# Two-layer trunk with forgetting attention, S5 state-space mixing and feed-forward blocks

A Trainium2 kernel in Tile, and a series of changes to it. Each change is traced through the code, then its result is given.

The kernel runs 1024 tokens of width 1024 through a forgetting-attention layer and an S5 layer, each followed by a feed-forward block whose products are cut into a Strassen-like scheme. Operands are split into a high and a low part, so that three matmuls on TensorE stand for one fp32 product in the PSUM tile `ps`. SBUF working tiles come from `Rings`: a ring name gives the next page number, and each page is a tag with one slot, so a new tile waits until the earlier tile on that page has had its last access. Weights stream in plan order through `_load`, `_cut` and `take`, while generators such as `s5_params`, `s5_rot` and `s5_in` are advanced by `next` beside the main loops. Dependences between tiles, including the DRAM tiles such as `rot_d`, follow the order in which the code issues the accesses.

## The inputs

The reference program's inputs, by name, type and shape:

~~~text
x: float32 [1, 1024, 1024]
fox_w_in: float32 [1, 1024, 4112]
fox_b_f: float32 [1, 16]
fox_q_gain: float32 [1, 64]
fox_k_gain: float32 [1, 64]
fox_w_out: float32 [1, 1024, 1024]
s5_w_in: float32 [1, 1024, 1024]
s5_log_dt: float32 [1, 64]
s5_lam_re: float32 [1, 64, 64]
s5_lam_im: float32 [1, 64, 64]
s5_b_re: float32 [1, 64, 64, 16]
s5_b_im: float32 [1, 64, 64, 16]
s5_c_re: float32 [1, 64, 16, 64]
s5_c_im: float32 [1, 64, 16, 64]
s5_d: float32 [1, 1024]
s5_w_glu: float32 [1, 1024, 1024]
s5_w_out: float32 [1, 1024, 1024]
mix_pre_gain: float32 [2, 1024]
mix_post_gain: float32 [2, 1024]
ffn_pre_gain: float32 [2, 1024]
ffn_post_gain: float32 [2, 1024]
ffn_w_gate: float32 [2, 1024, 2816]
ffn_w_up: float32 [2, 1024, 2816]
ffn_w_down: float32 [2, 2816, 1024]
~~~

## The kernel

This version passes the check below. Parts that the changes do not touch are left out, as marked.

~~~python
import math
from contextlib import ExitStack, nullcontext
import concourse.bass as bass
import concourse.tile as tile
from concourse import mybir
from concourse.masks import make_identity
from concourse._compat import with_exitstack
F32 = mybir.dt.float32
F32R = mybir.dt.float32r
AF = mybir.ActivationFunctionType
ALU = mybir.AluOpType
P = 128
D = 1024
NT = 8
NH = 16
HD = 64
FF = 2816
NF = FF // P
EPS = 1e-6
NEG = -1e30
NPG = 38
LNEXP = 'natural_log_exp_and_others'
MAGIC = 1.5 * 2.0 ** 23
PROJ = (0, 1)
AHEAD = 30
GP = 0
AX = 1.0
LAG = 8
PTB = (2,)
PVB = (3,)
def f32(ap):
    return ap.bitcast(F32)
class Rings:
    def __init__(self, tc, pool, n):
        self.pool, self.n, self.uid, self.r = pool, n, 0, {}
    def set(self, **rings):
        for k, v in rings.items():
            self.r[k] = [list(v), 0]
    def widen(self, ring, pg):
        l, k = self.r[ring][0], self.r[ring][1] % len(self.r[ring][0])
        self.set(**{ring: l[k:k + 1] + [pg] + l[k + 1:] + l[:k]})
    def __call__(self, ring, shape=(P, D), dt=F32):
        r = self.r[ring]
        pg = r[0][r[1] % len(r[0])]
        r[1] += 1
        self.uid += 1
        return self.pool.tile(list(shape), dt, tag=f"p{pg}", name=f"{ring}_{self.uid}")
class Half:
    def __init__(self, parts, hf):
        self.t, self.c = parts, slice(hf * 512, hf * 512 + 512)
    def __getitem__(self, i):
        return self.t[i[1] // 4][:, i[1] % 4, self.c]
class Operands:
    def __init__(self, T):
        self.T, self.F = T, {}
        self.tiles = {n: T.hp.tile([P, 2, 4, 512], F32R, tag="H", name=T.nm(n)) for n in ("B11", "B21", "B22", "T1")}
    def hold(self, n, i):
        if (n, i) not in self.F:
            self.F[n, i] = self.T.R("hold", (P, 4, 256))
        return self.F[n, i]
    def split(self, n, c, src):
        nc, t = self.T.nc, self.tiles[n]
        nc.scalar.copy(t[:, 0, :, c], src)
        nc.vector.tensor_sub(t[:, 1, :, c], src, f32(t[:, 0, :, c]))
    def put(self, xn, tb, banks):
        T, nc = self.T, self.T.nc
        V = nc.vector
# ... lines 68 to 84 left out
    def late(self, n):
        V, F = self.T.nc.vector, self.F
# ... lines 87 to 99 left out
    def __call__(self, n, k):
        t = self.tiles[n]
        if isinstance(t, list):
            return t[0][k // 2][:, k % 2], t[1][k // 2][:, k % 2]
        return t[:, 0, k], t[:, 1, k]
def weave(*streams):
    st = [[g, 0.0, max(t, 1e-6)] for g, t in streams]
    while st:
        s = min(st, key=lambda e: e[1] / e[2])
        try:
            s[1] += next(s[0])
        except StopIteration:
            st.remove(s)
def run(g):
    for _ in g:
        pass
def chain(*gs):
    for g in gs:
        yield from g
class Trunk:
    def __init__(self, ctx, tc, A, out):
        self.tc, self.nc, self.A, self.out = tc, tc.nc, A, out
        nc = self.nc
        mk = lambda name, bufs, **k: ctx.enter_context(tc.tile_pool(name=name, bufs=bufs, **k))
# ... lines 124 to 128 left out
        self.ps = mk("ps", 1, space=bass.MemoryType.PSUM).tile([P, 8 * 512], F32, name="ps")
# ... lines 130 to 136 left out
        self.ident = c.tile([P, P], F32, name="ident")
        make_identity(nc, self.ident)
        nc.scalar.preload_act_table_set("sqrt_and_others")
        self.eps = c.tile([P, 1], F32, name="eps")
        nc.vector.memset(self.eps, EPS)
        self.one = c.tile([P, 1], F32, name="one")
# ... lines 143 to 145 left out
    def nm(self, s):
        self.uid += 1
        return f"{s}{self.uid}"
    def S(self, name, shape=(P, D)):
        self.nS += 1
        return self.bank(self.slots[self.nS % len(self.slots)], 2, shape)
    def bank(self, i, n, shape):
        m = 1
        for x in shape[1:]:
            m *= x
        ps = self.ps[:, i * 512:i * 512 + m]
        if len(shape) == 3:
            ps = ps.rearrange("p (a b) -> p a b", b=shape[2])
        elif len(shape) == 4:
            ps = ps.rearrange("p (a b c) -> p a b c", b=shape[2], c=shape[3])
        return ps
    def pb(self, ring, shape=(P, 512)):
        r = self.B.setdefault(ring, [0])
        bank = ring[r[0] % len(ring)]
        r[0] += 1
        return self.bank(4 + bank, 1, shape)
    def small(self, name, shape=(P, 1)):
        return self.sm.tile(list(shape), F32, tag=name, name=self.nm(name))
    def dram(self, name, shape):
        return self.dr.tile(list(shape), F32, tag=name, name=name)
    def bcast(self, v, n, parts=P):
        return bass.AP(tensor=v.tensor, offset=v.offset, ap=[[0, parts], [1, n]])
    def plan(self, *items):
        self.W += items
    def _load(self, i):
        if i < len(self.W) and i == len(self.loaded) and self.W[i][3] in self.done:
            src, shape = self.W[i][:2]
            raw = self.R(self.W[i][5] if len(self.W[i]) > 5 else "raw", shape)
            self.sp = self.nc.sync.dma_start(raw, src)
            self.loaded.append(raw)
# ... lines 181 to 196 left out
    def split(self, h, l, src):
        with self.tc.high_priority(-100):
            self.nc.scalar.copy(h, src)
            self.lsub.tensor_sub(l, src, f32(h))
    def take(self, ahead=1):
        i = self.taken
        self.taken += 1
        for j in range(i, i + 1 + ahead):
            self._cut(j)
        return self.cut[i]
    def cols(self, W, col):
        return (W[:, col:col + P].rearrange("(k p) n -> p k n", p=P), (P, 8, P), ("wh", "wl"), None, None)
    def rows(self, W, row, rings):
        return (W[row:row + P, :], (P, D), rings, None, None)
    def mm3(self, ps, lh, ll, rh, rl, start, stop):
        mm = self.nc.tensor.matmul
        mm(ps, lh, rh, start=start, stop=False)
        mm(ps, lh, rl, start=False, stop=False)
        mm(ps, ll, rh, start=False, stop=stop)
    def fm(self, ps, w, hT, half, step=4):
        wh, wl = w
        h, l = hT[half]
        for k in range(8):
            self.mm3(ps, wh[:, k, :], wl[:, k, :], h[:, k, :], l[:, k, :], k == 0, k == 7)
            if k % step == step - 1:
                yield 0.65 * step
    def new_hT(self):
        return [tuple(self.hp.tile([P, 8, 512], F32R, tag="H", name=self.nm("hT")) for _ in range(2))
                for _ in range(2)]
    def rstd(self, src, junk, part=None, out=None):
        nc = self.nc
        V = nc.vector
# ... lines 229 to 240 left out
        return rr
    def norm(self, src, gain, out, pool=False):
        nc = self.nc
        rr = self.rstd(src, out)
# ... lines 245 to 258 left out
    def hT_dst(self, hT, tb):
        h, l = hT[tb // 4]
        c = (tb % 4) * P
        return lambda k0: (h[:, k0:k0 + 4, c:c + P], l[:, k0:k0 + 4, c:c + P])
    def gain(self, ring, v):
        g = self.R(ring)
        self.nc.sync.dma_start(g, self.bcast(v, D))
        return g
    def fox_setup(self):
        nc, A, c = self.nc, self.A, self.cst
        self.bones = c.tile([P, P], F32R, name="bones")
# ... lines 270 to 272 left out
        self.cmask = c.tile([P, P], F32, name="cmask")
# ... lines 274 to 277 left out
        for nm_, s in (("fox_q_gain", HD ** -0.5), ("fox_k_gain", 1.0)):
            t = c.tile([P, 1], F32, name=nm_ + "c")
# ... lines 280 to 285 left out
        self.bf = c.tile([NH, 1], F32, name="bf")
# ... lines 287 to 323 left out
    def qk_proj(self, w, hT, hf, st):
# ... lines 325 to 329 left out
        X, Y = st[hf] = self.R("pt", (P, 2, 512)), self.R("pt", (P, 2, 512), F32R)
# ... lines 331 to 335 left out
    def qk_norm(self, which, hf, st):
        nc = self.nc
        X, Y = st[hf]
# ... lines 339 to 365 left out
        def tr(hf):
            p2 = self.pb(self.proj, (P, 4, 2, HD))
            for i in range(4):
                tb = hf * 4 + i
                nc.tensor.transpose(p2[:, i].rearrange("p a b -> p (a b)"), vf[:, tb * P:tb * P + P], self.ident)
            nc.scalar.copy(vt[hf][:, :, :, 0:HD], p2)
            nc.vector.tensor_sub(vt[hf][:, :, :, HD:P], p2, f32(vt[hf][:, :, :, 0:HD]))
# ... lines 373 to 442 left out
        def load_bias(h):
            An[h] = self.R("An")
            nc.sync.dma_start(An[h], self.bcast(self.negc[h:h + 1, :], D))
# ... lines 446 to 519 left out
    def fox(self, hT, og_d, begin, outr):
        c = [{} for _ in range(8)]
        o = [None] * 8
        weave((self.qkv(hT, c[0], 0), 11.0), (begin, 4.0))
        self.proj = PROJ
        self.R.set(pt=list(range(25, 29)))
        att = self.attend(c, o)
        held = [next(att)]
        def until(hp):
            while held and held[0][1] <= hp:
                yield held[0][0]
                held.clear()
                for x in att:
                    held.append(x)
                    break
        for hp in range(8):
            if hp == 7:
                a, f, b = self.qkp
                pages = f + [15, 16, 29, 33] + a + b + [17, 18, 19]
                self.R.set(woh=pages[0::2], wol=pages[1::2], **outr)
            fill = [self.pre_out(4)] if hp == 7 else [self.qkv(hT, c[hp + 1], hp + 1)]
            if hp:
                fill.insert(GP, self.gate(hp - 1, o, hT, og_d))
            weave((until(hp), 28.5 * AX), (chain(*fill), 34.0 * (hp < 7) + 10.4 * (hp > 0)))
        run(self.gate(7, o, hT, og_d))
    def pre_out(self, n):
        self.wo_pre = []
        for _ in range(n):
            self.wo_pre.append(self.take())
            yield 2.0
    def out_proj(self, xload, gpost, gpre, x_d, order=range(8), ops=None):
        nc, R = self.nc, self.R
        ws = self.wo_pre
        act = self.take()
        while len(ws) < 8:
            ws.append(self.take())
        hT = ops or self.new_hT()
        g1, g2 = self.gain("gn", gpost), self.gain("gn", gpre)
        def after(tb, ps):
            x, y = R("x"), R("y")
            nc.sync.dma_start(x, xload(tb))
            self.norm(ps, g1, y)
            nc.vector.tensor_add(x, x, y)
            nc.sync.dma_start(x_d[:, tb, :], x)
            y = R("y")
            self.norm(x, g2, y)
            return y
        def turn(t, y):
            if ops:
                ops.put(y, t, (0, 1, 2, 3))
            else:
                self.to_fm(y, self.hT_dst(hT, t), (0, 1, 2, 3))
        pend = []
        for tb in order:
            sh, sl = act if tb == order[0] else self.take()
            ps = self.S("pso")
            for k in range(8):
                for c in (slice(0, 512), slice(512, 1024)):
                    self.mm3(ps[:, c], sh[:, k, :], sl[:, k, :], ws[k][0][:, c], ws[k][1][:, c], k == 0, k == 7)
                if k == 3 and pend:
                    turn(*pend.pop(0))
            pend.append((tb, after(tb, ps)))
        for x in pend:
            turn(*x)
        return hT
    def ffn_plan(self, i, g_d, extra=()):
        A = self.A
        Wg, Wu, Wd = A["ffn_w_gate"][i], A["ffn_w_up"][i], A["ffn_w_down"][i]
        n = NF // 2
        for p in range(n):
            for W in (Wg, Wu):
                for f in (p, p + n):
                    self.plan(self.cols(W, f * P)[:2] + (None, None, None))
        W2 = Wd.rearrange("(h k q) c -> k q h c", h=2, q=P)
        V, sh, lo, hi, op = self.nc.vector, (P, 2, 512), slice(0, 512), slice(512, 1024), ("wdh", "wdl")
        def rows(r):
            return (Wd[r * P:r * P + P, :], (P, D), None, None, None)
        def sums(first, second):
            def cut(raw):
                b = self.cut[-1]
                t, h, l = self.R("t"), self.R("wdh", sh, F32R), self.R("wdl", sh, F32R)
                if second:
                    V.tensor_sub(t[:, hi], b[:, hi], b[:, lo])
                    V.tensor_sub(t[:, lo], raw[:, hi], t[:, hi])
                    V.tensor_sub(t[:, hi], raw[:, lo], t[:, lo])
                else:
                    V.tensor_sub(t[:, lo], raw, b[:, hi])
                    V.tensor_sub(t[:, hi], b[:, hi], b[:, lo])
                self.split(h, l, t.rearrange("p (a c) -> p a c", a=2))
                return h, l
            return cut
        def ga(x, k0=None):
            src = g_d[x][k0].rearrange("p (a c) -> p a c", a=2) if x < 3 else g_d[3][k0:min(k0 + 2, n)].rearrange("k p c -> p k c")
            m = src.shape[1]
            self.plan((src, (P, m, 512), ("gh", "gl"), None, None, "gr"))
        for p in range(n):
            ga(0, p)
            self.plan((W2[p][:, :, lo], sh, op, None, None))
        for p in range(n):
            ga(1, p)
            self.plan(rows(p), rows(p + n)[:2] + (sums(1, 1), None, None))
        for p in range(n):
            ga(2, p)
            self.plan(rows(p), (W2[p][:, 1, hi], (P, 512), sums(1, 0), None, None), *extra[p:p + 1])
        for p in range(0, n, 2):
            ga(3, p)
            src = W2[p:min(p + 2, n), :, 1, hi].rearrange("k q c -> q k c")
            self.plan((src, (P, src.shape[1], 512), op, None, None))
    def gate_up(self, B, g_d, beside=iter(()), when=lambda p, s: False):
        nc, R = self.nc, self.R
        V = nc.vector
        n = NF // 2
        raws, S, E, Z, U = {}, {}, {}, {}, {}
        def load(p, m):
            if p < n:
                raws[p, m] = [self.take(0) for _ in range(2)]
        def split(ring, names, key, src):
# ... lines 637 to 643 left out
            for i, x in enumerate(names):
                s = slice(4 * i, 4 * i + 4)
                E[key + (x,)] = h[:, s], l[:, s]
        def e1(p, m):
            split("a", ("A11", "A12"), (p, m), raws[p, m][0])
        def sa(p, m):
            r1, r2 = raws[p, m]
            t = S[p, m] = R("S", (P, 8, P))
            V.tensor_add(t[:, 0:4], r2[:, 0:4], r2[:, 4:8])
            V.tensor_sub(t[:, 4:8], t[:, 0:4], r1[:, 0:4])
            split("a", ("S1", "S2"), (p, m), t)
        def sb(p, m):
            t, r2 = raws[p, m]
            V.tensor_sub(t[:, 0:4], t[:, 0:4], r2[:, 0:4])
            V.tensor_sub(t[:, 4:8], t[:, 4:8], S.pop((p, m))[:, 4:8])
            split("a", ("S3", "S4"), (p, m), t)
        def e4(p, m):
            split("a2", ("A22",), (p, m), raws.pop((p, m))[1][:, 4:8])
        def mm(p, m, a, b, bank, start):
            h, l = E.pop((p, m, a))
            for k in range(4):
                bh, bl = B(b, k)
                for i, (x, y) in enumerate(((h, bh), (h, bl), (l, bh))):
                    nc.tensor.matmul(bank, x[:, k], y, start=start and k == i == 0, stop=True, skip_group_check=True)
# ... lines 668 to 679 left out
        for p in range(n):
            bank = {(x, m): self.bank(i + m, 1, (P, 512)) for x, i in (("X", p % 2 * 2), ("Y", 4), ("Z", 6)) for m in (0, 1)}
            z = [[R(r) for _ in range(2)] for r in ("s", "up")]
            def silu(m, x, src=None):
                if not m:
                    nc.scalar.activation(x, x if src is None else src, AF.Silu)
            def times(i, c, by=None):
                s, u = z[0][i][:, c], z[1][i][:, c]
                V.tensor_mul(s, s, u if by is None else by)
            for s in range(14):
# ... lines 690 to 692 left out
                X, Y, Q = (bank[i, m] for i in "XYZ")
# ... lines 694 to 736 left out
                elif s == 7:
                    e4(p, 1)
                if p == 0 and s in (1, 3):
                    B.late("T3" if s == 1 else "T4")
                if when(p, s):
                    next(beside, None)
    def down(self, finish, begin=lambda tb, m: None, beside=iter(()), steps=((),) * 4, extra=0, last=3):
        nc, R = self.nc, self.R
        V = nc.vector
        n = NF // 2
        lo, hi = slice(0, 512), slice(512, 1024)
        m = {tb: R("m") for tb in (4, 5, 6, 7, 0, 1, 2, 3)}
        X, Y = ([self.bank(2 * tb + i, 1, (P, 512)) for tb in range(4)] for i in (0, 1))
        def mm(bank, g, w, j, tb, start):
            t = slice(tb * P, tb * P + P)
            for i, (x, y) in enumerate(((g[0], w[0]), (g[0], w[1]), (g[1], w[0]))):
                nc.tensor.matmul(bank, x[:, j, t], y[:, j], start=start and i == 0, stop=True, skip_group_check=True)
        for ph in range(3):
            for p in range(n):
                g = self.take()
                if ph:
                    self.take()
                w = self.take()
                for tb in range(4):
                    mm(X[tb], g, w, 0, tb, p == ph == 0)
                    mm(Y[tb], g, w, 1, tb, p == 0)
                if ph == 2 and p < extra:
                    self.take()
                if p in steps[ph]:
                    next(beside, None)
            with self.tc.high_priority(AHEAD):
                for tb in range(4):
                    a, b = m[tb], m[4 + tb]
                    if ph == 0:
                        nc.scalar.copy(a[:, lo], X[tb])
                        V.tensor_add(a[:, lo], a[:, lo], Y[tb])
                    elif ph == 1:
                        nc.scalar.copy(a[:, hi], X[tb])
                        V.tensor_copy(b[:, lo], Y[tb])
                    else:
                        nc.scalar.copy(b[:, hi], Y[tb])
                        V.tensor_add(b[:, lo], b[:, lo], X[tb])
                        V.tensor_add(b[:, hi], b[:, hi], X[tb])
        for tb in range(4, 8):
            finish(tb, m[tb])
        js = list(range((n + 1) // 2))
        for i, grp in enumerate([[j] for j in js[:-last]] + [js[-last:]]):
            ops = [(self.take(), self.take()) for j in grp]
            if i in steps[3]:
                next(beside, None)
            for tb in range(4):
                for j, (g, w) in zip(grp, ops):
                    for k in range(min(2, n - 2 * j)):
                        mm(Y[tb], g, w, k, tb, False)
                if len(grp) > 1:
                    with self.tc.high_priority(AHEAD):
                        V.tensor_add(m[tb][:, hi], m[tb][:, hi], Y[tb])
                    finish(tb, m[tb])
            if i == 0:
                for tb in range(4):
                    begin(tb, m[tb])
        run(beside)
    def exp(self, x, out, tmp):
        V = self.nc.vector
        n, r, q = tmp(), tmp(), tmp()
        V.tensor_scalar(r, x, -87.3, 88.7, op0=ALU.max, op1=ALU.min)
        V.tensor_scalar(n, r, 1.0 / math.log(2.0), MAGIC, op0=ALU.mult, op1=ALU.add)
        V.tensor_scalar_sub(n, n, MAGIC)
        V.tensor_scalar(n, n, -126.0, 127.0, op0=ALU.max, op1=ALU.min)
        hi = 0.693359375
        V.scalar_tensor_tensor(r, n, -hi, r, op0=ALU.mult, op1=ALU.add)
        V.scalar_tensor_tensor(r, n, hi - math.log(2.0), r, op0=ALU.mult, op1=ALU.add)
        V.tensor_scalar_mul(q, r, 1.0 / 5040)
        for k in (720, 120, 24, 6, 2, 1):
            V.scalar_tensor_tensor(q, q, 1.0 / k, r, op0=ALU.add, op1=ALU.mult)
        V.tensor_scalar(n, n, 127.0, 2.0 ** 23, op0=ALU.add, op1=ALU.mult)
        e = tmp()
        V.tensor_copy(e.bitcast(mybir.dt.int32), n)
        V.scalar_tensor_tensor(q, q, 1.0, e, op0=ALU.add, op1=ALU.mult)
        V.scalar_tensor_tensor(out, x, -87.3, q, op0=ALU.is_ge, op1=ALU.mult)
    def s5_small(self):
        nc, A, c, R = self.nc, self.A, self.cst, self.R
        V = nc.vector
# ... lines 820 to 822 left out
        def tmp2():
            cnt[0] += 1
            return rw[:, cnt[0] - 1, 0:2]
# ... lines 826 to 840 left out
        def tmp():
            used[0] += 1
            return w[:, used[0] - 1]
        L = [tmp() for _ in range(4)]
# ... lines 845 to 852 left out
        m8 = self.m8 = c.tile([P, 32], F32, name="m8")
# ... lines 854 to 857 left out
        hpi = c.tile([P, 1], F32, name="hpi")
# ... lines 859 to 906 left out
        z = self.z = c.tile([P, 2, 32], F32, name="z5")
# ... lines 908 to 919 left out
        self.pw, self.R1, self.R2 = pw, R1, R2
    def cmul(self, ore, oim, xr, xi, yr, yi, k1, k2):
        tt = self.nc.vector.tensor_tensor
        tt(k1, xr, yr, op=ALU.mult)
# ... lines 924 to 928 left out
    def s5_params(self):
# ... lines 930 to 953 left out
        yield
        self.T_d, self.rot_d, self.cp_d = (self.dram(n, [8, P, D]) for n in ("T_d", "rot_d", "cp_d"))
        self.KT_d = self.dram("KT_d", [8, 16, D])
        sh, G = (P, 4, 8, 16), nc.gpsimd
        half = [slice(i * 64, i * 64 + 64) for i in range(2)]
        def finish(ch, bp):
            ps = self.S("psT", (P, 4, 2, P))
            for q in range(4):
                for i in range(2):
                    nc.tensor.transpose(ps[:, q, i], bp[:, i, q].rearrange("p j c -> p (j c)"), self.ident)
            T = R("s5w1", (P, D))
            nc.scalar.copy(T, ps.rearrange("p a b c -> p (a b c)"))
            nc.sync.dma_start(self.T_d[ch], T)
        bp = None
        for ch in range(8):
            if ch:
                finish(ch - 1, bp)
            pr = slice(4 * ch, 4 * ch + 4)
            cp, kg = R("s5w0", (P, 4, 2, 8, 16)), R("s5w1", (P, 2, 4, 8, 16))
            for i, op in enumerate((ALU.add, ALU.subtract)):
                G.tensor_tensor(kg[:, 0], self.coef(self.cc, i, pr), self.pwr(0, 0, pr), op=ALU.mult)
                G.tensor_tensor(kg[:, 1], self.coef(self.cc, 1 - i, pr), self.pwr(1, 0, pr), op=ALU.mult)
                for gi in range(2):
                    nc.scalar.copy(self.bs[half[i], :, gi], self.bb[half[gi], i, pr])
                    G.tensor_tensor(cp[half[i], :, gi], kg[half[gi], 0], kg[half[gi], 1], op=op)
            cp = cp.rearrange("p q g t c -> p q g (t c)")
            dd = self.dd
            v = A["s5_d"][0]
            nc.sync.dma_start(dd.rearrange("p a b -> p (a b)"),
                              bass.AP(tensor=v.tensor, offset=v.offset + ch * P, ap=[[0, 16], [1, P]]))
            G.tensor_mul(dd, dd, self.ident[0:16, None, 0:16].to_broadcast([16, 8, 16]))
            yield
            with self.tc.issue_after(self.sp.ins):
                nc.sync.dma_start(self.cp_d[ch], cp.rearrange("p q g n -> p (q g n)"))
            pk = self.S("psK", (P, 4, P))
            for q in range(4):
                for gi in range(2):
                    nc.tensor.matmul(pk[gi * 64:gi * 64 + 16, q], self.bs[:, q, gi], cp[:, q, gi], start=True, stop=True)
            KT = R("s5w1", (16, 4, 2, P))
            for gi in range(2):
                nc.scalar.copy(KT[:, :, gi], pk[gi * 64:gi * 64 + 16])
            KT = KT.rearrange("p q g n -> p (q g) n")
            G.tensor_add(KT[:, :, 0:16], KT[:, :, 0:16], dd)
            nc.sync.dma_start(self.KT_d[ch], KT.rearrange("p g n -> p (g n)"))
            bp, k = R("s5w0", (P, 2, 4, 8, 16)), R("s5w1", (P, 2, 4, 8, 16))
            self.prod(G, bp[:, 0], self.coef(self.bb, 0, pr), self.pwr(0, 1, pr), self.coef(self.bb, 1, pr),
                      self.pwr(1, 1, pr), ALU.subtract, k[:, 0])
            self.prod(G, bp[:, 1], self.coef(self.bb, 0, pr), self.pwr(1, 1, pr), self.coef(self.bb, 1, pr),
                      self.pwr(0, 1, pr), ALU.add, k[:, 1])
            yield
        finish(7, bp)
    def s5_rot(self):
        R, sh, V = self.R, (P, 4, 8, 16), self.nc.vector
        for ch in range(8):
            pr = slice(4 * ch, 4 * ch + 4)
            rot, k = R("s5w0", sh[:1] + (2,) + sh[1:]), R("s5w1", sh[:1] + (2,) + sh[1:])
            def e1(i):
                return self.R1[:, i, :, pr].rearrange("p n a -> p a n")[:, :, None, :].to_broadcast(sh)
            def e2(i):
                return self.R2[:, i, :, pr].rearrange("p n a -> p a n")[:, :, :, None].to_broadcast(sh)
            self.prod(V, rot[:, 0], e1(0), e2(0), e1(1), e2(1), ALU.subtract, k[:, 0])
            self.prod(V, rot[:, 1], e1(0), e2(1), e1(1), e2(0), ALU.add, k[:, 1])
            yield
            with self.tc.issue_after(self.sp.ins):
                self.nc.sync.dma_start(self.rot_d[ch], rot.rearrange("p i a b c -> p (i a b c)"))
    def pwr(self, i, o, pr):
        return self.pw[:, i, o:o + 8, pr].rearrange("p n a -> p a n")[:, :, :, None].to_broadcast((P, 4, 8, 16))
    def coef(self, X, i, pr):
        return X[:, i, pr, None, :].to_broadcast((P, 4, 8, 16))
    def prod(self, eng, out, x1, y1, x2, y2, op, k):
        eng.tensor_tensor(out, x1, y1, op=ALU.mult)
        eng.tensor_tensor(k, x2, y2, op=ALU.mult)
        eng.tensor_tensor(out, out, k, op=op)
    def s5_tables(self, ch):
        R, dma = self.R, self.nc.sync.dma_start
        T, rot = R("T", (P, 4, 2, P)), R("rot", (P, 2, 4, P))
        dma(T.rearrange("p a b c -> p (a b c)"), self.T_d[ch])
        dma(rot.rearrange("p a b c -> p (a b c)"), self.rot_d[ch])
        self.tab[ch] = [T, rot]
        yield
        cp = R("cp", (P, 4, 2, P))
        dma(cp.rearrange("p a b c -> p (a b c)"), self.cp_d[ch])
        self.tab[ch].append(cp)
        if ch < 3:
            self.M.append(R("M", (P, 8, P)))
            self.nc.gpsimd.memset(self.M[ch], 0.0)
        M, KT = self.M[ch % 3], self.KT_d[ch].rearrange("p (g n) -> p g n", n=P)
        for j in range(8):
            s = 7 - j
            dma(M[j * 16:j * 16 + 16, :, s * 16:], KT[:, :, 0:P - s * 16])
    def s5_states(self, ch):
        nc, R = self.nc, self.R
        V = nc.vector
# ... lines 1047 to 1055 left out
        E = [self.pb((0, 1), (P, 4, P)) for _ in range(2)]
# ... lines 1057 to 1076 left out
        S = R("S5", (P, 4, 2, P))
        V.memset(S[:, :, :, 0:1], 0.0)
        a, b_ = slice(0, P - 1), slice(1, P)
        for i, op in enumerate((ALU.subtract, ALU.add)):
            W = R("W", (P, 2, 4, P))
# ... lines 1082 to 1088 left out
    def in_turn(self):
        return self.tc.issue_after(self.pe.ins) if self.pe else nullcontext()
    def s5_out(self, ch, yT):
# ... lines 1092 to 1094 left out
        Y = R("Y", (P, 8, P))
        py = [self.pb((2, 3), (P, 4, P)) for _ in range(2)]
        for gi in range(2):
            with self.in_turn():
                for q in range(4):
                    nc.tensor.matmul(py[gi][:, q], u[:, 2 * q + gi], M[:, 2 * q + gi], start=True, stop=False)
                    self.pe = nc.tensor.matmul(py[gi][:, q], S[:, q, gi], cp[:, q, gi], start=False, stop=True)
            nc.scalar.activation(Y.rearrange("p t (q g c) -> p g q t c", g=2, c=16)[:, gi],
                                 py[gi].rearrange("p q (t c) -> p q t c", c=16), AF.Gelu_apprx_tanh)
# ... lines 1104 to 1109 left out
        for hf in range(2):
            h, l = yT[hf]
            src = ps[:, hf * 4:hf * 4 + 4].rearrange("p a b -> p (a b)")
            nc.scalar.copy(h[:, ch], src)
            self.last = nc.vector.tensor_sub(l[:, ch], src, f32(h[:, ch]))
        yield 0.9
    def s5_w_in_cut(self, k):
        def cut(raw):
            if k == 0:
                self.wi5 = self.new_hT()
            for hf in range(2):
                h, l = self.wi5[hf]
                s = raw[:, hf * 512:hf * 512 + 512]
                self.nc.scalar.copy(h[:, k], s)
                self.nc.gpsimd.tensor_sub(l[:, k], s, f32(h[:, k]))
        return cut
    def s5_in(self, tb, x, rr):
        nc = self.nc
        h, l = self.R("ih", (P, 8, P), F32R), self.R("il", (P, 8, P), F32R)
        for k0 in (0, 4):
            ps = self.pb((0, 1, 2, 3), (P, 4, P))
            for k in range(4):
                nc.tensor.transpose(ps[:, k], x[:, (k0 + k) * P:(k0 + k + 1) * P], self.ident)
            for k in range(4):
                g = self.g5[:, k0 + k:k0 + k + 1]
                nc.scalar.activation(h[:, k0 + k], ps[:, k], AF.Copy, scale=g)
            for k in range(4):
                g = self.g5[:, k0 + k:k0 + k + 1]
                nc.vector.scalar_tensor_tensor(l[:, k0 + k], ps[:, k], g, f32(h[:, k0 + k]), op0=ALU.mult,
                                               op1=ALU.subtract)
        for hf in range(2):
            wh, wl = self.wi5[hf]
            pu = self.bank(2 * hf + tb % 2, 1, (P, 512))
            for k in range(8):
                self.mm3(pu, h[:, k], l[:, k], wh[:, k], wl[:, k], k == 0, k == 7)
            for c in range(4):
                u, p = self.U[4 * hf + c][:, :, 7 - tb], pu[:, c * P:c * P + P].rearrange("p (g c) -> p g c", c=16)
                if c % 2:
                    nc.scalar.activation(u, p, AF.Copy, scale=rr)
                else:
                    nc.vector.tensor_scalar_mul(u, p, rr)
            yield
    def s5_mix(self, fill):
        parts = [], []
        yT = [tuple(Half(p, hf) for p in parts) for hf in range(2)]
        st = {ch: self.s5_states(ch) for ch in range(2)}
        self.slots = (0,)
        def step(d, ch, n=1):
            for _ in range(n):
                if ch in d:
                    next(d[ch], None)
        tab = {ch: self.s5_tables(ch) for ch in range(1, 8)}
        def fills(n):
            for _ in range(n):
                next(fill, None)
        step(st, 0, 3)
        fills(1)
        step(tab, 1)
        fills(1)
        step(tab, 1)
        step(st, 0, 8)
        step(st, 1, 2)
        for ch in range(8):
            if ch in (0, 2):
                for p in parts:
                    p.append(self.hp.tile([P, 4, D], F32R, tag="H", name=self.nm("yT")))
            out = self.s5_out(ch, yT)
            step(st, ch + 1)
            if ch == 7:
                with self.in_turn():
                    next(gl)
            if ch == 0:
                fills(1)
                step(tab, 2)
                fills(1)
                step(tab, 2)
            next(out)
            if ch == 2:
                run(fill)
                self.slots = (0, 2)
            if ch + 2 < 8:
                st[ch + 2] = self.s5_states(ch + 2)
                step(st, ch + 2)
            next(out)
            step(tab, ch + 3)
            step(st, ch + 1)
            if ch == 1:
                fills(2)
            if ch == 2:
                self.R.set(raw=[23, 24])
                self.done.add("glu")
                self._load(self.taken)
                self._load(self.taken + 1)
            if ch == 5:
                gl = self.glu_start(yT)
                next(gl)
            step(st, ch + 2)
            step(st, ch + 1)
            next(out, None)
            next(out, None)
            step(tab, ch + 3)
        return yT
    def glu_start(self, yT):
        self.R.set(wh=[19, 20], wl=[21, 22])
        self.glu0 = {}
        def start(f, ps):
            w = self.take(1 - f)
            self.glu0[f] = [(p, self.fm(p, w, yT, hf, 2)) for hf, p in enumerate(ps)]
            for _ in range(2):
                for p, g in self.glu0[f]:
                    next(g)
        ps = self.S("pglu", (P, 2, 512))
        self.slots = (2 - self.slots[self.nS % 2],)
# ... lines 1223 to 1227 left out
        yield
    def glu(self, yT, gs_d):
        nc, R = self.nc, self.R
        self.slots = (0, 2)
        R.set(wh=[4, 3], wl=[6, 5])
        self.wo_pre = []
        for f in range(8):
            w = self.take() if f not in self.glu0 else None
            gt = R("gt" if f < 7 else "gtk")
            if f >= 1:
                self.wo_pre.append(self.take())
            for hf in range(2):
                s = slice(hf * 512, hf * 512 + 512)
                ps, g = self.glu0[f][hf] if f in self.glu0 else (self.pb((0, 1, 2, 3)), None)
                run(g or self.fm(ps, w, yT, hf))
                sg = R("sg5", (P, 512))
                nc.scalar.activation(sg, ps, AF.Sigmoid)
                h, l = yT[hf]
                with self.tc.issue_after(self.last.ins):
                    nc.vector.tensor_add(gt[:, s], f32(h[:, f]), f32(l[:, f]))
                nc.vector.tensor_mul(gt[:, s], gt[:, s], sg)
            if f < 7:
                nc.sync.dma_start(gs_d[f * P:f * P + P, :], gt)
                if f == 6:
                    self.done.add("gs6")
            else:
                self.lastk = gt.rearrange("p (a b) -> p a b", b=P)
        self.done.add("gs")
@with_exitstack
def trunk(ctx: ExitStack, tc: tile.TileContext, A, out):
    T = Trunk(ctx, tc, A, out)
# ... lines 1259 to 1264 left out
    def wo(W, k):
        return T.rows(W, k * P, ("woh", "wol"))
    def act_plan(src, name, order=range(8)):
        def cut(tb):
            def f(raw):
                h, l = R("wh", (P, 8, P), F32R), R("wl", (P, 8, P), F32R)
                T.split(h[:, 0:7], l[:, 0:7], raw)
                T.split(h[:, 7], l[:, 7], T.lastk[:, tb])
                return h, l
            return f
        return [(src[0:7 * P, tb * P:tb * P + P].rearrange("(k p) n -> p k n", p=P), (P, 7, P), cut(tb), name + "6",
                  name) for tb in order]
    for hp in range(8):
# ... lines 1278 to 1282 left out
        for x in it:
            T.plan(*x)
    turns = (0, 4, 1, 5, 2, 6, 3, 7)
    act = act_plan(og_d, "og", turns)
    wos = [wo(A["fox_w_out"][0], k) for k in range(8)]
    T.plan(*wos[:4], T.cols(Wi, 3 * D + 7 * P), act[0], *wos[4:], *act[1:])
    g_d = [[T.dram(f"g{i}{x}_d", [NF // 2, P, D if x < 3 else 512]) for x in range(4)] for i in range(2)]
    T.ffn_plan(0, g_d[0], [T.rows(A["s5_w_in"][0], k * P, T.s5_w_in_cut(k)) for k in range(8)])
    for f in range(8):
        T.plan(T.cols(A["s5_w_glu"][0], f * P)[:3] + (("glu",) * 2 if f == 0 else (None,) * 2))
        if f >= 1:
            T.plan(wo(A["s5_w_out"][0], f - 1))
    act = act_plan(gs_d, "gs", turns)
    T.plan(act[0], wo(A["s5_w_out"][0], 7), *act[1:])
    T.ffn_plan(1, g_d[1])
    OUTR = dict(woh=rg(7, 15), wol=rg(15, 23), x=[23, 24], y=[25, 26, 27], gn=[28, 29, 30])
    OUT0 = dict(x=[23, 24], y=[25, 26, 27],
                gn=[21, 22], ogk=[32])
    R.set(pw=[29], R1=[30], R2=[31], s5t0=[34], s5t1=[32], s5t2=[33], s5w0=[28], s5w1=[32], fx=[4, 17], fj=[6],
          ih=[7, 13, 14, 17, 27, 19, 21, 23], il=[10, 16, 15, 18, 3, 20, 22, 24], U=[8, 9, 11, 12, 0, 1, 2, 5], bb=[34],
          cc=[33], cp=[34, 13, 17], T=[33, 7, 14], M=[30, 16, 18], rot=[29, 10, 15], u=[25, 8, 9], Z=[4], k=[6],
          S5=[26, 11, 3], Y=[27], W=[28, 32], gt=[31, 32], sg5=[33], gtk=[34])
    R.set(**{f"p{i}": [i] for i in [*range(7, 15), 35]}, vt=rg(15, 19), pth=rg(19, 22), ptl=rg(22, 25), pt=rg(25, 29) + [23, 24], An=[29, 30], Pt=[31, 32],
          o=[33, 34], x=[15, 16, 17, 18, 22, 13], y=[30, 12, 14], gn=[33], wf=[34], wr=[32], fg=[19, 20, 21])
    x0 = A["x"][0]
    hT = T.new_hT()
    g0 = []
    def first_norm(tbs, banks):
        for tb in tbs:
            T.norm(xs[tb], g0[0], ys[tb], tb % 2 == 1)
            T.to_fm(ys[tb], T.hT_dst(hT, tb), banks)
            yield 1.0
    xs, ys = {}, {}
    for tb in range(8):
        xs[tb], ys[tb] = R("x"), R("y")
        nc.sync.dma_start(xs[tb], x0[tb * P:tb * P + P, :])
        if tb == 0:
# ... lines 1320 to 1322 left out
            T._load(1)
    T.fox_setup()
    run(first_norm(range(0, 4), (0, 1, 2, 3)))
    T.fox(hT, og_d, first_norm(range(4, 8), (2, 3)), OUT0)
    xr = x0.rearrange("(p b) d -> p b d", b=8)
    R.set(hold=[28, 30, 31, 34, 36, 37], t1=[20])
    B = T.out_proj(lambda tb: xr[:, tb, :], A["mix_post_gain"][0], A["ffn_pre_gain"][0], x1_d, turns, Operands(T))
    orr = out[0].rearrange("(p b) d -> p b d", b=8)
    gp = []
    ys = {}
    def fin0(tb, m):
        if not gp:
            gp.append(T.gain("s", A["ffn_post_gain"][0]))
        x = R("fx")
        nc.sync.dma_start(x, x1_d[:, tb, :])
        rr = T.rstd(m, R("fj"))
        nc.vector.scalar_tensor_tensor(m, m, rr, gp[0], op0=ALU.mult, op1=ALU.mult)
        nc.vector.tensor_add(m, x, m)
        nc.sync.dma_start(x2_d[:, tb, :], m)
        ys[tb] = m, T.rstd(m, R("fj"), out=T.rr5[:, tb:tb + 1])
    R.widen("raw", 14)
    R.set(ops=rg(7, 14) + [19] + rg(15, 19), ah=[3, 4, 20], al=[5, 6, 21], a2=[36, 37], S=[23, 24], s=[25, 26, 27],
          up=[22, 35], gr=[7, 8])
    T.slots = (4,)
    first = {0: (8, 10, 12), 1: (5, 6, 8, 9, 10, 12)}
    T.gate_up(B, g_d[0], T.s5_params(), lambda p, s: s in first.get(p, (5, 12)))
    T.slots = (0, 2)
    R.set(t=[15, 16], gh=[9, 37, 3], gl=[10, 36, 18], wdh=[11, 12, 35], wdl=[13, 5, 29], m=rg(19, 27), s=[27])
    T.down(fin0, beside=T.s5_rot(), steps=((0, 1, 3, 4, 6, 7), (), (2, 5, 8), ()), extra=8)
    T.U = [R("U", (P, 8, 8, 16)) for _ in range(8)]
    T.tab, T.st, T.M, T.pe = {}, {}, [], None
    ins = [T.s5_in(tb, *ys[tb]) for tb in (4, 5, 6, 7, 0, 1, 2, 3)]
    run(T.s5_tables(0))
    for tb in range(8):
        next(ins[tb])
        if tb >= LAG:
            next(ins[tb - LAG])
    yT = T.s5_mix(next(i) for i in ins[8 - LAG:])
    R.set(raw=[0, 1, 2], **OUTR)
    T.glu(yT, gs_d)
    R.set(hold=[31, 32, 33, 35, 36, 37], t1=[30])
    B = T.out_proj(lambda tb: x2_d[:, tb, :], A["mix_post_gain"][1], A["ffn_pre_gain"][1], x3_d, turns, Operands(T))
    R.widen("raw", 14)
    R.set(ops=rg(7, 14) + [19] + rg(15, 19), ah=[3, 4, 20], al=[5, 6, 21], a2=[22, 28], S=[23, 24, 25], s=[26, 27, 29],
          up=[30, 34, 31], gr=[32, 33])
    T.gate_up(B, g_d[1])
    R.set(t=[15, 16], gh=[35, 36, 37], gl=[7, 8, 9], wdh=rg(10, 13) + [17],
          wdl=[13, 18, 21, 34], m=rg(22, 30), x=[3, 4, 20, 19], y=[5, 6], y4=[5, 6, 15, 16], j=[31], s=[30])
    gp1, part = [], {}
    def begin1(tb, m):
        y, sp = R("y4"), T.sq.tile([P, 1], F32, tag=f"sq{tb}", name=T.nm("sq"))
        nc.gpsimd.tensor_mul(y[:, 0:512], m[:, 0:512], gp1[0][:, 0:512])
        nc.scalar.activation(R("j")[:, 0:512], m[:, 0:512], AF.Square, accum_out=sp)
        x = R("x")
        nc.sync.dma_start(x, x3_d[:, tb, :])
        part[tb] = x, y, sp
    def fin1(tb, m):
        if not gp1:
            gp1.append(T.gain("s", A["ffn_post_gain"][1]))
        x, y, sp = part.get(tb) or (R("x"), R("y"), None)
        if sp is None:
            nc.sync.dma_start(x, x3_d[:, tb, :])
        c = slice(0 if sp is None else 512, D)
        (nc.vector if tb == 3 else nc.gpsimd).tensor_mul(y[:, c], m[:, c], gp1[0][:, c])
        rr = T.rstd(m, R("j"), sp)
        for s in (slice(0, 512), slice(512, D)) if tb == 3 else (slice(0, D),):
            nc.vector.scalar_tensor_tensor(x[:, s], y[:, s], rr, x[:, s], op0=ALU.mult, op1=ALU.add)
            nc.sync.dma_start(orr[:, tb, s], x[:, s])
    T.down(fin1, begin1)
_INS = ['x', 'fox_w_in', 'fox_b_f', 'fox_q_gain', 'fox_k_gain', 'fox_w_out', 's5_w_in', 's5_log_dt', 's5_lam_re',
        's5_lam_im', 's5_b_re', 's5_b_im', 's5_c_re', 's5_c_im', 's5_d', 's5_w_glu', 's5_w_out', 'mix_pre_gain',
        'mix_post_gain', 'ffn_pre_gain', 'ffn_post_gain', 'ffn_w_gate', 'ffn_w_up', 'ffn_w_down']
_OUTS = [((1, 1024, 1024), 'float32')]
def kernel(**inputs):
# ... lines 1397 to 1403 left out
    for name in _INS:
        a = _np.ascontiguousarray(inputs[name])
        arrays[f"in_{name}_dram"] = a
        args[name] = nc.dram_tensor(f"in_{name}_dram", a.shape, _mybir.dt.from_np(a.dtype), kind="ExternalInput").ap()
    outs = []
    for i, (shape, dtype) in enumerate(_OUTS):
        dt = _mybir.dt.from_np(_np.dtype(dtype))
        outs.append(nc.dram_tensor(f"out_{i}_dram", shape, dt, kind="ExternalOutput").ap())
# ... lines 1412 to 1416 left out
~~~

## The check

Each version is built for the chip and then run in the instruction-level simulator with its race detector on. The run must end, and the outputs must be finite and agree with the reference within bounds. A version can fail by a data race (a PSUM bank conflict among them), a semaphore race, a deadlock, NaN or inf, wrong values, a read of memory that it has not written, or a refusal by the build. The simulator fills memory that was never written with NaN and refuses most reads of bytes that still belong to an earlier tile. Tile gives a tile its slot at its first write; tiles of one tag take their slots in the order in which the code first writes them, while other ready work may be reordered; a deadlock over slots is found when the kernel is built.

## Change 1, to the kernel above

~~~diff
--- before.py
+++ after.py
@@ -576,12 +576,10 @@
             for k in range(8):
                 for c in (slice(0, 512), slice(512, 1024)):
                     self.mm3(ps[:, c], sh[:, k, :], sl[:, k, :], ws[k][0][:, c], ws[k][1][:, c], k == 0, k == 7)
-                if k == 3 and pend:
+                if k == 6 and pend:
                     turn(*pend.pop(0))
             pend.append((tb, after(tb, ps)))
-        for x in pend:
-            turn(*x)
-        return hT
+        return hT, lambda: turn(*pend[0])
     def ffn_plan(self, i, g_d, extra=()):
         A = self.A
         Wg, Wu, Wd = A["ffn_w_gate"][i], A["ffn_w_up"][i], A["ffn_w_down"][i]
@@ -625,7 +623,7 @@
             ga(3, p)
             src = W2[p:min(p + 2, n), :, 1, hi].rearrange("k q c -> q k c")
             self.plan((src, (P, src.shape[1], 512), op, None, None))
-    def gate_up(self, B, g_d, beside=iter(()), when=lambda p, s: False):
+    def gate_up(self, B, end, g_d, beside=iter(()), when=lambda p, s: False):
         nc, R = self.nc, self.R
         V = nc.vector
         n = NF // 2
@@ -1003,7 +1001,7 @@
             yield
         finish(7, bp)
     def s5_rot(self):
-        R, sh, V = self.R, (P, 4, 8, 16), self.nc.vector
+        R, sh, G = self.R, (P, 4, 8, 16), self.nc.gpsimd
         for ch in range(8):
             pr = slice(4 * ch, 4 * ch + 4)
             rot, k = R("s5w0", sh[:1] + (2,) + sh[1:]), R("s5w1", sh[:1] + (2,) + sh[1:])
@@ -1011,8 +1009,8 @@
                 return self.R1[:, i, :, pr].rearrange("p n a -> p a n")[:, :, None, :].to_broadcast(sh)
             def e2(i):
                 return self.R2[:, i, :, pr].rearrange("p n a -> p a n")[:, :, :, None].to_broadcast(sh)
-            self.prod(V, rot[:, 0], e1(0), e2(0), e1(1), e2(1), ALU.subtract, k[:, 0])
-            self.prod(V, rot[:, 1], e1(0), e2(1), e1(1), e2(0), ALU.add, k[:, 1])
+            self.prod(G, rot[:, 0], e1(0), e2(0), e1(1), e2(1), ALU.subtract, k[:, 0])
+            self.prod(G, rot[:, 1], e1(0), e2(1), e1(1), e2(0), ALU.add, k[:, 1])
             yield
             with self.tc.issue_after(self.sp.ins):
                 self.nc.sync.dma_start(self.rot_d[ch], rot.rearrange("p i a b c -> p (i a b c)"))
@@ -1326,7 +1324,7 @@
     T.fox(hT, og_d, first_norm(range(4, 8), (2, 3)), OUT0)
     xr = x0.rearrange("(p b) d -> p b d", b=8)
     R.set(hold=[28, 30, 31, 34, 36, 37], t1=[20])
-    B = T.out_proj(lambda tb: xr[:, tb, :], A["mix_post_gain"][0], A["ffn_pre_gain"][0], x1_d, turns, Operands(T))
+    B, end = T.out_proj(lambda tb: xr[:, tb, :], A["mix_post_gain"][0], A["ffn_pre_gain"][0], x1_d, turns, Operands(T))
     orr = out[0].rearrange("(p b) d -> p b d", b=8)
     gp = []
     ys = {}
@@ -1345,10 +1343,10 @@
           up=[22, 35], gr=[7, 8])
     T.slots = (4,)
     first = {0: (8, 10, 12), 1: (5, 6, 8, 9, 10, 12)}
-    T.gate_up(B, g_d[0], T.s5_params(), lambda p, s: s in first.get(p, (5, 12)))
+    T.gate_up(B, end, g_d[0], T.s5_params(), lambda p, s: s in first.get(p, (5, 12)))
     T.slots = (0, 2)
     R.set(t=[15, 16], gh=[9, 37, 3], gl=[10, 36, 18], wdh=[11, 12, 35], wdl=[13, 5, 29], m=rg(19, 27), s=[27])
-    T.down(fin0, beside=T.s5_rot(), steps=((0, 1, 3, 4, 6, 7), (), (2, 5, 8), ()), extra=8)
+    T.down(fin0, beside=T.s5_rot(), steps=((0, 2, 4, 6, 8), (), (), (0, 1, 2, 3)), extra=8)
     T.U = [R("U", (P, 8, 8, 16)) for _ in range(8)]
     T.tab, T.st, T.M, T.pe = {}, {}, [], None
     ins = [T.s5_in(tb, *ys[tb]) for tb in (4, 5, 6, 7, 0, 1, 2, 3)]
@@ -1361,11 +1359,11 @@
     R.set(raw=[0, 1, 2], **OUTR)
     T.glu(yT, gs_d)
     R.set(hold=[31, 32, 33, 35, 36, 37], t1=[30])
-    B = T.out_proj(lambda tb: x2_d[:, tb, :], A["mix_post_gain"][1], A["ffn_pre_gain"][1], x3_d, turns, Operands(T))
+    B, end = T.out_proj(lambda tb: x2_d[:, tb, :], A["mix_post_gain"][1], A["ffn_pre_gain"][1], x3_d, turns, Operands(T))
     R.widen("raw", 14)
     R.set(ops=rg(7, 14) + [19] + rg(15, 19), ah=[3, 4, 20], al=[5, 6, 21], a2=[22, 28], S=[23, 24, 25], s=[26, 27, 29],
           up=[30, 34, 31], gr=[32, 33])
-    T.gate_up(B, g_d[1])
+    T.gate_up(B, end, g_d[1])
     R.set(t=[15, 16], gh=[35, 36, 37], gl=[7, 8, 9], wdh=rg(10, 13) + [17],
           wdl=[13, 18, 21, 34], m=rg(22, 30), x=[3, 4, 20, 19], y=[5, 6], y4=[5, 6, 15, 16], j=[31], s=[30])
     gp1, part = [], {}
~~~

The change moves each `turn` to `k == 6`, returns the last one from `out_proj` as `end` for `gate_up`, and moves `s5_rot` to GpSimd with new `steps`. Two things are to be checked: whether all eight `rot_d` chunks are issued before `s5_tables` reads them, and whether the last `turn` writes its columns of the `Operands` tiles before `gate_up` reads them.

With `steps=((0, 2, 4, 6, 8), (), (), (0, 1, 2, 3))` phase 0 advances `s5_rot` five times, since `n` is 11. The last phase has the groups `[0]`, `[1]`, `[2]` and `[3, 4, 5]` and advances it four times. Each of the eight chunks yields once, before its store, so the ninth `next` issues the store of chunk 7. That is inside `down`, ahead of `run(T.s5_tables(0))`, and this place holds.

`order` has eight blocks, ending with block 7. A `turn` runs at `k == 6` only for a block already in `pend`, so the loop runs seven turns and leaves block 7. `out_proj` returns that turn as a lambda, and `gate_up` receives it as `end`. The diff changes only the signature there, and the unchanged body predates the parameter, so nothing calls it.

`ops.put` therefore never runs for block 7. In the first layer's `gate_up`, `B.late("T3" if s == 1 else "T4")` works on `F`, the tiles drawn by `hold`. Block 7's columns there have no writer, and the read meets unwritten memory.

Verdict: it reads memory that it has not written, or goes out of bounds.

Result: the version read memory that it had not written, or went out of bounds.

~~~text
RuntimeError: Attempt to read data for sbuf tensor hold_693_7429 (id: 1326) accessed memory that's partially uninitialized
~~~

## Change 2, to the kernel above

~~~diff
--- before.py
+++ after.py
@@ -762,7 +762,7 @@
                     mm(Y[tb], g, w, 1, tb, p == 0)
                 if ph == 2 and p < extra:
                     self.take()
-                if p in steps[ph]:
+                if ph == 0 and p % 2 == 0:
                     next(beside, None)
             with self.tc.high_priority(AHEAD):
                 for tb in range(4):
@@ -1003,7 +1003,7 @@
             yield
         finish(7, bp)
     def s5_rot(self):
-        R, sh, V = self.R, (P, 4, 8, 16), self.nc.vector
+        R, sh, G = self.R, (P, 4, 8, 16), self.nc.gpsimd
         for ch in range(8):
             pr = slice(4 * ch, 4 * ch + 4)
             rot, k = R("s5w0", sh[:1] + (2,) + sh[1:]), R("s5w1", sh[:1] + (2,) + sh[1:])
@@ -1011,8 +1011,8 @@
                 return self.R1[:, i, :, pr].rearrange("p n a -> p a n")[:, :, None, :].to_broadcast(sh)
             def e2(i):
                 return self.R2[:, i, :, pr].rearrange("p n a -> p a n")[:, :, :, None].to_broadcast(sh)
-            self.prod(V, rot[:, 0], e1(0), e2(0), e1(1), e2(1), ALU.subtract, k[:, 0])
-            self.prod(V, rot[:, 1], e1(0), e2(1), e1(1), e2(0), ALU.add, k[:, 1])
+            self.prod(G, rot[:, 0], e1(0), e2(0), e1(1), e2(1), ALU.subtract, k[:, 0])
+            self.prod(G, rot[:, 1], e1(0), e2(1), e1(1), e2(0), ALU.add, k[:, 1])
             yield
             with self.tc.issue_after(self.sp.ins):
                 self.nc.sync.dma_start(self.rot_d[ch], rot.rearrange("p i a b c -> p (i a b c)"))
@@ -1348,7 +1348,7 @@
     T.gate_up(B, g_d[0], T.s5_params(), lambda p, s: s in first.get(p, (5, 12)))
     T.slots = (0, 2)
     R.set(t=[15, 16], gh=[9, 37, 3], gl=[10, 36, 18], wdh=[11, 12, 35], wdl=[13, 5, 29], m=rg(19, 27), s=[27])
-    T.down(fin0, beside=T.s5_rot(), steps=((0, 1, 3, 4, 6, 7), (), (2, 5, 8), ()), extra=8)
+    T.down(fin0, beside=T.s5_rot(), steps=((0, 2, 4, 6, 8), (), (), (0, 1, 2, 3)), extra=8)
     T.U = [R("U", (P, 8, 8, 16)) for _ in range(8)]
     T.tab, T.st, T.M, T.pe = {}, {}, [], None
     ins = [T.s5_in(tb, *ys[tb]) for tb in (4, 5, 6, 7, 0, 1, 2, 3)]
~~~

The change computes the `s5_rot` products on GpSimd and advances `beside` in `down` at even `p` of phase 0, with new `steps` for the last phase. Two things are to be checked: whether the `next(beside, None)` calls and `run(beside)` store all of `rot_d` before `s5_tables` loads it, and whether the single pages of `s5w0` and `s5w1` are released between chunks without a circular wait.

In `down`, `n` is 11, so `ph == 0 and p % 2 == 0` is true for six values of `p`. The last phase has four groups, and `steps[3]` names all four, which makes ten advances. `s5_rot` yields once per chunk, between its products and its store. Advance two stores chunk 0, advance nine stores chunk 7, and the tenth returns `None`. All eight stores stand in code before `run(T.s5_tables(0))`, so every load of `rot_d` has its write to wait for.

`s5w0` is page 28 and `s5w1` is page 32. The last access of `rot` is its store, and that of `k` is the final GpSimd addition. Both are issued before the `R` calls of the next chunk, so each slot wait points backwards in the code. The store follows `self.sp.ins`, a load already issued. The rings set for `down` name neither page, so no weight split there needs the slot of `rot` or `k`. The operands come from page rings, not from `ps`, which GpSimd cannot reach by the Trainium skill's GPSIMD Engine Reference.

Verdict: it passes the check.

Result: the version passed the check.

## Change 3, on top of change 2

~~~diff
--- before.py
+++ after.py
@@ -762,7 +762,7 @@
                     mm(Y[tb], g, w, 1, tb, p == 0)
                 if ph == 2 and p < extra:
                     self.take()
-                if ph == 0 and p % 2 == 0:
+                if p in steps[ph]:
                     next(beside, None)
             with self.tc.high_priority(AHEAD):
                 for tb in range(4):
@@ -782,8 +782,7 @@
         js = list(range((n + 1) // 2))
         for i, grp in enumerate([[j] for j in js[:-last]] + [js[-last:]]):
             ops = [(self.take(), self.take()) for j in grp]
-            if i in steps[3]:
-                next(beside, None)
+            next(beside, None)
             for tb in range(4):
                 for j, (g, w) in zip(grp, ops):
                     for k in range(min(2, n - 2 * j)):
@@ -977,6 +976,7 @@
                     nc.scalar.copy(self.bs[half[i], :, gi], self.bb[half[gi], i, pr])
                     G.tensor_tensor(cp[half[i], :, gi], kg[half[gi], 0], kg[half[gi], 1], op=op)
             cp = cp.rearrange("p q g t c -> p q g (t c)")
+            nc.sync.dma_start(self.cp_d[ch], cp.rearrange("p q g n -> p (q g n)"))
             dd = self.dd
             v = A["s5_d"][0]
             nc.sync.dma_start(dd.rearrange("p a b -> p (a b)"),
~~~

The change restores the `steps[ph]` test, advances `beside` in every group of the last phase of `down`, and adds a store of `cp` to `cp_d[ch]` before the existing one. Two things are to be checked: whether the added store can wait for `cp` on the sync queue without a circular wait, and whether `s5_rot` stores all of `rot_d` before `s5_tables` loads it.

The added store stands after the four `G.tensor_tensor` calls that write `cp`. Those calls need page 28 for `cp` and page 32 for `kg`. From the second chunk on, the earlier holders are `bp` and `T` of the chunk before, whose last accesses are the transposes in `finish(ch - 1, bp)` and the store to `T_d`. Both are issued earlier in the code, so the sync queue can stall at the added store only on work ahead of it. `bp` of the same chunk then waits for both stores of `cp`, which also stand ahead of it. No wait points forward. Both stores write the DRAM tile slice `cp_d[ch]`, so the second is ordered behind the first and they do not race. They carry the same bytes, with no write of `cp` between them, so the content is unchanged.

Phase 0 advances `s5_rot` at `p` 0, 2, 4, 6 and 8, and phases 1 and 2 have empty `steps`. The groups `[0]`, `[1]`, `[2]` and `[3, 4, 5]` add four advances. Eight chunks with one `yield` each need nine, and the ninth stores chunk 7. `run(T.s5_tables(0))` comes after `down`, so each `rot_d` load follows its store.

Verdict: it passes the check.

Result: the version passed the check.

## Change 4, to the kernel above

~~~diff
--- before.py
+++ after.py
@@ -25,7 +25,6 @@
 AHEAD = 30
 GP = 0
 AX = 1.0
-LAG = 8
 PTB = (2,)
 PVB = (3,)
 def f32(ap):
@@ -1123,7 +1122,7 @@
                 self.nc.scalar.copy(h[:, k], s)
                 self.nc.gpsimd.tensor_sub(l[:, k], s, f32(h[:, k]))
         return cut
-    def s5_in(self, tb, x, rr):
+    def s5_in(self, tb, x, rr, cuts):
         nc = self.nc
         h, l = self.R("ih", (P, 8, P), F32R), self.R("il", (P, 8, P), F32R)
         for k0 in (0, 4):
@@ -1137,13 +1136,14 @@
                 g = self.g5[:, k0 + k:k0 + k + 1]
                 nc.vector.scalar_tensor_tensor(l[:, k0 + k], ps[:, k], g, f32(h[:, k0 + k]), op0=ALU.mult,
                                                op1=ALU.subtract)
-        for hf in range(2):
-            wh, wl = self.wi5[hf]
-            pu = self.bank(2 * hf + tb % 2, 1, (P, 512))
+        for a, b in zip(cuts, cuts[1:]):
+            wh, wl = self.wi5[a // 512]
+            s = slice(a % 512, a % 512 + b - a)
+            pu = self.bank(2 * (a > 0) + tb % 2, 1, (P, b - a))
             for k in range(8):
-                self.mm3(pu, h[:, k], l[:, k], wh[:, k], wl[:, k], k == 0, k == 7)
-            for c in range(4):
-                u, p = self.U[4 * hf + c][:, :, 7 - tb], pu[:, c * P:c * P + P].rearrange("p (g c) -> p g c", c=16)
+                self.mm3(pu, h[:, k], l[:, k], wh[:, k, s], wl[:, k, s], k == 0, k == 7)
+            for c in range(a // P, b // P):
+                u, p = self.U[c][:, :, 7 - tb], pu[:, c * P - a:c * P - a + P].rearrange("p (g c) -> p g c", c=16)
                 if c % 2:
                     nc.scalar.activation(u, p, AF.Copy, scale=rr)
                 else:
@@ -1165,8 +1165,9 @@
         step(st, 0, 3)
         fills(1)
         step(tab, 1)
-        fills(1)
+        fills(2)
         step(tab, 1)
+        fills(2)
         step(st, 0, 8)
         step(st, 1, 2)
         for ch in range(8):
@@ -1185,6 +1186,8 @@
                 step(tab, 2)
             next(out)
             if ch == 2:
+                fills(2)
+            if ch == 4:
                 run(fill)
                 self.slots = (0, 2)
             if ch + 2 < 8:
@@ -1298,7 +1301,7 @@
     OUTR = dict(woh=rg(7, 15), wol=rg(15, 23), x=[23, 24], y=[25, 26, 27], gn=[28, 29, 30])
     OUT0 = dict(x=[23, 24], y=[25, 26, 27],
                 gn=[21, 22], ogk=[32])
-    R.set(pw=[29], R1=[30], R2=[31], s5t0=[34], s5t1=[32], s5t2=[33], s5w0=[28], s5w1=[32], fx=[4, 17], fj=[6],
+    R.set(pw=[29], R1=[30], R2=[31], s5t0=[34], s5t1=[32], s5t2=[33], s5w0=[28], s5w1=[32], fx=[4, 33], fj=[6],
           ih=[7, 13, 14, 17, 27, 19, 21, 23], il=[10, 16, 15, 18, 3, 20, 22, 24], U=[8, 9, 11, 12, 0, 1, 2, 5], bb=[34],
           cc=[33], cp=[34, 13, 17], T=[33, 7, 14], M=[30, 16, 18], rot=[29, 10, 15], u=[25, 8, 9], Z=[4], k=[6],
           S5=[26, 11, 3], Y=[27], W=[28, 32], gt=[31, 32], sg5=[33], gtk=[34])
@@ -1351,13 +1354,11 @@
     T.down(fin0, beside=T.s5_rot(), steps=((0, 1, 3, 4, 6, 7), (), (2, 5, 8), ()), extra=8)
     T.U = [R("U", (P, 8, 8, 16)) for _ in range(8)]
     T.tab, T.st, T.M, T.pe = {}, {}, [], None
-    ins = [T.s5_in(tb, *ys[tb]) for tb in (4, 5, 6, 7, 0, 1, 2, 3)]
+    ins = {tb: T.s5_in(tb, *ys[tb], (0, 512, 1024) if tb > 3 else (0, 256, 512, 768, 1024)) for tb in range(8)}
     run(T.s5_tables(0))
-    for tb in range(8):
+    for tb in (4, 5, 6, 7, 0, 1, 2, 3):
         next(ins[tb])
-        if tb >= LAG:
-            next(ins[tb - LAG])
-    yT = T.s5_mix(next(i) for i in ins[8 - LAG:])
+    yT = T.s5_mix(next(ins[tb]) for tb in (4, 0, 1, 2, 3, 5, 6, 7, 0, 1, 2, 3, 0, 1, 2, 3))
     R.set(raw=[0, 1, 2], **OUTR)
     T.glu(yT, gs_d)
     R.set(hold=[31, 32, 33, 35, 36, 37], t1=[30])
~~~

The change splits the `s5_in` product by column cuts, spreads the pieces over `s5_mix` up to `ch == 4`, and moves one `fx` page from 17 to 33. Two things are to be checked: whether every column of `U[ch]` is written before `s5_states(ch)` reads it, and whether the `ih` and `il` pages shared with `cp`, `S5` and `Y` are released without a circular wait.

For blocks 0 to 3 the third piece, columns 512 to 767, writes `U[4]` and `U[5]`. First pieces run before `s5_mix`; `fill` hands out the other sixteen in the order `(4, 0, 1, 2, 3, 5, 6, 7, 0, 1, 2, 3, 0, 1, 2, 3)`, so block 3's third piece is number twelve. Five fills precede the loop, and two each fall at `ch` 0, 1 and 2, which makes eleven. Number twelve waits for `run(fill)` at `ch == 4`.

`st[4]` is created at `ch == 2`, after the eleventh fill. All its steps fall at `ch` 2 and 3, because iteration 4 steps only 5 and 6. `s5_states(4)` thus reads `U[4]` before the code writes `U[4][:, :, 4]`, where 4 is `7 - tb`. The later write can only be ordered behind that read. Block 3 enters with old bytes of page 0, and the output is wrong.

`Y` (page 27) and the third `S5` (page 3) wait for block 0's `ih` and `il`, last read by piece thirteen. That piece uses bank 2 and needs neither tile, so no circle forms there. `cp` on 13 and 17 waits for pieces six and eight, which need no `cp`.

Verdict: it gives wrong values.

Result: the version gave wrong values.

~~~text
output 0 (1, 1024, 1024): relative error 1.184e-01 (under 2e-2 is asked for); farthest at (0, 755, 267): -5.424595355987549 for 4.781996250152588
~~~
